# A change to a kernel

A Trainium2 kernel in Tile for eight cores. Each change is traced through the code before it is run; then its result is given, and at the end why.

## The inputs

From the reference program:

~~~python
D_MODEL = 1024
BATCH = 1
SEQ = 512
DEPTH = 1
N_BRANCH = 3
POOL_WINDOWS = (2, 4, 8, 16)
POOL_WIDTH = D_MODEL // 2
POOL_GROUP = POOL_WIDTH // len(POOL_WINDOWS)
CONV_WIDTH = D_MODEL // 2
CONV_K = 3
HEAD_DIM = 64
ATTN_GROUPS = ((128, 1), (512, 4), (2048, 16))
HEADS_PER_GROUP = 4
N_HEADS = HEADS_PER_GROUP * len(ATTN_GROUPS)
ATTN_WIDTH = N_HEADS * HEAD_DIM
ATTN_OUT = HEADS_PER_GROUP * HEAD_DIM
ATTN_BLOCK = 128
D_FF = 4 * D_MODEL
EPS = 1e-6
MASK_VALUE = -1e30
OFF_POOL = 0
OFF_CONV_B = OFF_POOL + POOL_WIDTH
OFF_CONV_C = OFF_CONV_B + CONV_WIDTH
OFF_CONV_X = OFF_CONV_C + CONV_WIDTH
OFF_Q = OFF_CONV_X + CONV_WIDTH
OFF_K = OFF_Q + ATTN_WIDTH
OFF_V = OFF_K + ATTN_WIDTH
OFF_GATE = OFF_V + ATTN_WIDTH
IN_COLS = OFF_GATE + N_BRANCH * D_MODEL
kernel_name = "hybrid_pool_conv_dilated_attn_block"
_drawn_inputs = setup_float32
def setup_float32(seed: int = 0) -> dict:
    key = jax.random.key(0)
    ks = jax.random.split(key, 17)
    L, D = DEPTH, D_MODEL
    def nrm(k, shape, fan_in):
        return jax.random.normal(k, shape, jnp.float32) * (fan_in ** -0.5)
    def gain(k, shape):
        return 1.0 + 0.02 * jax.random.normal(k, shape, jnp.float32)
    return {
        "x": jax.random.normal(ks[0], (BATCH, SEQ, D), jnp.float32),
        "norm_mix": gain(ks[1], (L, D)),
        "w_in": nrm(ks[2], (L, D, IN_COLS), D),
        "b_gate": 0.01 * jax.random.normal(ks[3], (L, N_BRANCH * D), jnp.float32),
        "pool_mix": nrm(ks[4], (L, len(POOL_WINDOWS), POOL_GROUP, POOL_GROUP), POOL_GROUP),
        "pool_scale": gain(ks[5], (L, POOL_WIDTH)),
        "conv_w": nrm(ks[6], (L, CONV_K, CONV_WIDTH), CONV_K),
        "q_gain": gain(ks[7], (L, HEAD_DIM)),
        "k_gain": gain(ks[8], (L, HEAD_DIM)),
        "w_pool_up": nrm(ks[9], (L, POOL_WIDTH, D), POOL_WIDTH),
        "w_conv_out": nrm(ks[10], (L, CONV_WIDTH, D), CONV_WIDTH),
        "w_attn_up": nrm(ks[11], (L, ATTN_OUT, D), ATTN_OUT),
        "w_o": nrm(ks[12], (L, D, D), D),
        "norm_mlp": gain(ks[13], (L, D)),
        "w_ff1": nrm(ks[14], (L, D, D_FF), D),
        "w_ff2": nrm(ks[15], (L, D_FF, D), D_FF),
    }
def setup_float32(seed=0):
    import zlib
    import numpy as np
    out = dict(_drawn_inputs(seed))
    spreads = {}
    factors = {'norm_mix': 2.752,
     'b_gate': 21.853,
     'pool_scale': 28.255,
     'q_gain': 30.061,
     'k_gain': 30.652,
     'norm_mlp': 12.317}
    for name, (base, spread) in spreads.items():
        noise = np.random.default_rng([zlib.crc32(name.encode()), seed]).standard_normal(out[name].shape)
        drawn = base * np.exp(spread * noise) if base else spread * noise
        out[name] = __import__('jax').numpy.asarray(drawn.astype(out[name].dtype))
    for name, factor in factors.items():
        out[name] = (out[name] * factor).astype(out[name].dtype)
    return out
def setup_inputs():
    return {k: jnp.asarray(v).astype(jnp.bfloat16) for k, v in setup_float32(0).items()}
~~~

## The kernel

This version passes the check below.

~~~python
import ml_dtypes
import numpy as np
import concourse.bass as bass
from concourse import mybir
BF = mybir.dt.bfloat16
F32 = mybir.dt.float32
F16 = mybir.dt.float16
ALU = mybir.AluOpType
AF = mybir.ActivationFunctionType
AX = mybir.AxisListType
ET = mybir.EngineType
GROUPS = [list(range(8))]
ALL = ("core_a", "core_b", "hbm")
NEG = -1e30
EPS = 1e-6
def input_shard_spec():
    return {
        "x": (None, ALL, None),
        "conv_w": (None, None, ALL),
        "w_pool_up": (None, None, ALL),
        "w_conv_out": (None, None, ALL),
        "w_attn_up": (None, None, ALL),
        "w_o": (None, None, ALL),
        "w_ff1": (None, None, ALL),
        "w_ff2": (None, None, ALL),
    }
def _constants():
    bf = ml_dtypes.bfloat16
    ident = np.eye(128, dtype=np.float32)
    l = np.arange(128)
    dl = l[:, None] - l[None, :]
    def m0(drho):
        rel = 4 * dl + drho
        return np.where((rel >= 0) & (rel <= 128), 0.0, NEG)
    m1 = np.where(dl >= 0, 0.0, NEG)
    m2 = np.where((dl >= 0) & (dl % 4 == 0), 0.0, NEG)
    tab = np.stack([m0(1), m0(0), m0(-1), m1, m2], 1)
    band = np.zeros((4, 128, 288), np.float32)
    for g in range(4):
        w = 2 ** (g + 1)
        s = np.arange(128)[:, None]
        t = np.arange(144)[None, :]
        inw = (t - s >= 0) & (t - s < w)
        first = inw / np.minimum(t + 1, w)
        rest = inw / w
        d = (t == s) * 1.0
        band[g, :, :144] = first - d
        band[g, :, 144:] = rest - d
    return ident.astype(bf), tab.reshape(128, 640).astype(bf), band.astype(bf)
def kernel(tc, ins, outs):
    nc = tc.nc
    out = outs[0]
    c_id, c_msk, c_band = (nc.inline_tensor(a, name=f"const{i}") for i, a in enumerate(_constants()))
    with (
        tc.sbuf_pool(name="w", bufs=1) as wp,
        tc.sbuf_pool(name="work", bufs=2) as sp,
        tc.psum_pool(name="mm", bufs=4) as pm,
        tc.psum_pool(name="tp", bufs=2) as pt,
        tc.psum_pool(name="sc", bufs=1) as ps,
    ):
        manual = tc.manual_schedule(engines={ET.PE, ET.Activation, ET.DVE, ET.Pool, ET.SP})
        manual.__enter__()
        ident = wp.tile([128, 128], BF, name="ident")
        xo = wp.tile([64, 1024], BF, name="xo")
        nc.sync.dma_start(out=xo[:], in_=ins["x"][0])
        vnm = wp.tile([8, 128], BF, name="vnm")
        nc.sync.dma_start(out=ident[:], in_=c_id[:, :])
        nc.gpsimd.dma_start(out=vnm[:], in_=ins["norm_mix"][0].rearrange("(a p) -> a p", p=128))
        wiq = ins["w_in"][0].rearrange("(a p) n -> p a n", p=128)
        wq = wp.tile([128, 8, 9, 64], BF, name="wq")
        pid_a = nc.scalar.partition_id()
        for g in range(3):
            nc.scalar.dma_start(out=wq[:, :, g, :], in_=wiq[:, :, bass.ds(2816 + g * 256 + (pid_a // 2) * 64, 64)])
        pid = nc.sync.partition_id()
        warm = wp.tile([128, 512], BF, name="warm")
        nc.vector.memset(warm[:], 0.0)
        epst = wp.tile([128, 1], F32, name="epst")
        nc.vector.memset(epst[:], EPS / 4096)
        onesb = wp.tile([128, 128], BF, name="onesb")
        nc.vector.memset(onesb[:], 1.0)
        oneh = wp.tile([1, 1], F16, name="oneh")
        nc.vector.memset(oneh[:], 1.0)
        scr = wp.tile([128, 1], F32, name="scr")
        nc.scalar.activation(scr[:], epst[:], AF.Sqrt)
        j = pid // 2
        par = pid % 2
        wcb = wp.tile([128, 8, 2, 64], BF, name="wcb")
        wxp = wp.tile([128, 8, 2, 64], BF, name="wxp")
        def head(base, g, slot):
            off = base + g * 256 + j * 64
            nc.sync.dma_start(out=wq[:, :, slot, :], in_=wiq[:, :, bass.ds(off, 64)])
        tab = wp.tile([128, 5, 128], BF, name="tab")
        msk = wp.tile([128, 2, 6, 128], BF, name="msk")
        band = wp.tile([128, 288], BF, name="band")
        wg = wp.tile([128, 3, 8, 128], BF, name="wg")
        mix = wp.tile([128, 4, 128], BF, name="mix")
        pup = wp.tile([128, 4, 128], BF, name="pup")
        wpc = wp.tile([128, 8, 128], BF, name="wpc")
        wat = wp.tile([128, 4, 128], BF, name="wat")
        wo = wp.tile([128, 8, 128], BF, name="wo")
        def gate_load(e):
            nc.sync.dma_start(out=wg[:, e], in_=wiq[:, :, bass.ds(4352 + e * 1024 + pid * 128, 128)])
        vec = wp.tile([32, 128], BF, name="vec")
        nc.gpsimd.memset(vec[:], 0.0)
        for row, v in ((26, "q_gain"), (27, "k_gain")):
            nc.sync.dma_start(out=vec[row : row + 1].rearrange("o (h f) -> o h f", h=2), in_=ins[v][:, :].unsqueeze(1).to_broadcast([1, 2, 64]))
        nc.sync.dma_start(out=vec[16:20, :], in_=ins["pool_scale"][0].rearrange("(a p) -> a p", p=128))
        nc.sync.dma_start(out=vec[23:26, 0:64], in_=ins["conv_w"][0])
        nmlp = ins["norm_mlp"][0].rearrange("(a p) -> a p", p=128)
        nc.sync.dma_start(out=vec[8:9, :], in_=nmlp[bass.ds(pid, 1), :])
        bg = ins["b_gate"][0].rearrange("(e n) -> e n", e=3)
        nc.sync.dma_start(out=vec[20:23, :], in_=bg[:, bass.ds(pid * 128, 128)])
        pid_v = nc.vector.partition_id()
        par_v = pid_v % 2
        ident2 = wp.tile([128, 128], BF, name="ident2")
        ue = wp.tile([64, 6, 128], BF, name="ue")
        nc.vector.memset(ue[:, 0:2, 0:1], 0.0)
        w1 = [wp.tile([128, 8, 256], BF, name=f"w1{h}") for h in range(2)]
        w1s = ins["w_ff1"][0].rearrange("(a p) n -> p a n", p=128)
        w2 = [wp.tile([128, 8, 2, 128], BF, name=f"w2{h}") for h in range(2)]
        w2s = ins["w_ff2"][0].rearrange("(r h p a) n -> h p r (a n)", r=8, h=2, a=2)
        def late(dst, src, mark):
            nc.gpsimd.memset(mark, 0.0)
            nc.sync.dma_start(out=dst, in_=src)
        hn = [wp.tile([128, 8, 4, 64], BF, name=f"hn{h}") for h in range(2)]
        rxa = wp.tile([128, 8, 64], F16, name="rxa")
        rsd = wp.tile([128, 8, 64], BF, name="rsd")
        pcs = wp.tile([128, 2, 2, 128], BF, name="pcs")
        pca = [wp.tile([128, 8, 256], BF, name=f"pca{r}") for r in range(2)]
        ys = [wp.tile([128, 128], BF, name=f"ys{r}") for r in range(2)]
        ya = [wp.tile([128, 8, 128], BF, name=f"ya{r}") for r in range(2)]
        ms = [wp.tile([128, 256], BF, name=f"ms{r}") for r in range(2)]
        ma = [wp.tile([128, 8, 256], BF, name=f"ma{r}") for r in range(2)]
        x1s = [wp.tile([128, 256], BF, name=f"x1s{r}") for r in range(2)]
        x1g = [wp.tile([128, 256], BF, name=f"x1g{r}") for r in range(2)]
        x1a = [wp.tile([128, 8, 256], BF, name=f"x1a{r}") for r in range(2)]
        sss = [wp.tile([128, 2], F32, name=f"sss{r}") for r in range(2)]
        ssa = [wp.tile([128, 8, 2], F32, name=f"ssa{r}") for r in range(2)]
        hid = [[wp.tile([128, 256], BF, name=f"hid{r}{m}") for m in range(4)] for r in range(2)]
        hida = [[wp.tile([128, 8, 256], BF, name=f"hida{r}{m}") for m in range(4)] for r in range(2)]
        fin = [wp.tile([128, 128], BF, name=f"fin{t}") for t in range(4)]
        fo = [wp.tile([128, 8, 128], BF, name=f"fo{t}") for t in range(4)]
        x1t = [wp.tile([128, 2, 128], BF, name=f"x1t{r}") for r in range(2)]
        shared = [*hn, rxa, rsd, *pca, *ya, *ma, *x1a, *ssa, *sum(hida, []), *fo]
        with tc.collective(replica_groups=GROUPS, shared_outs=[t[:] for t in shared], sems=31) as cc:
            sems = iter(cc.sems)
            def send(dst, src, **kw):
                s = next(sems)
                n = cc.remote_dma_broadcast_einops(dst, src, remote_sem=s, **kw)
                cc.wait_inc(s, n, acquire=[dst])
            AG = dict(repeat="R p f -> S p R f")
            mm = nc.tensor.matmul
            wps0 = pm.tile([128, 512], F32, name="wps0", tag="mm")
            def keep_warm(n, cols=256):
                for i in range(n):
                    mm(wps0[:, 0:cols], lhsT=warm[:, 0:128], rhs=warm[:, 0:cols], start=True, stop=True, skip_group_check=True)
            keep_warm(5, 512)
            tpa = pt.tile([128, 8, 64], BF, name="tpa", tag="tp")
            for k in range(8):
                nc.tensor.transpose(tpa[:, k, :], xo[:, 128 * k : 128 * k + 128], ident[0:64, 0:64])
            vnp = pm.tile([128, 8], BF, name="vnp", tag="mm")
            nc.tensor.transpose(vnp[:], vnm[:], ident[0:8, 0:8])
            gmix = wp.tile([128, 8], F32, name="gmix")
            nc.vector.tensor_copy(gmix[:], vnp[:])
            tpb = pt.tile([128, 8, 64], BF, name="tpb", tag="tp")
            for k in range(8):
                nc.tensor.transpose(tpb[:, k, :], xo[:, 128 * k : 128 * k + 128], ident[0:64, 0:64])
            xg = [wp.tile([128, 4, 64], BF, name=f"xg{h}") for h in range(2)]
            for h in range(2):
                nc.vector.tensor_tensor(xg[h][:].rearrange("p k (q l) -> p k q l", q=4), tpa[:, 4 * h : 4 * h + 4].rearrange("p k (l q) -> p k q l", q=4), gmix[:, 4 * h : 4 * h + 4].unsqueeze(2).unsqueeze(3).to_broadcast([128, 4, 4, 16]), ALU.mult)
                send(hn[h][:].rearrange("p R a b -> p R (a b)"), xg[h][:].rearrange("p a b -> p (a b)"), **AG)
            sqT = wp.tile([128, 8, 64], BF, name="sqT")
            nc.scalar.activation(sqT[:].rearrange("p k (q l) -> p k q l", q=4), tpb[:].rearrange("p k (l q) -> p k q l", q=4), AF.Square)
            ssp = pm.tile([128, 64], F32, name="ssp", tag="mm")
            for k in range(8):
                mm(ssp[:], lhsT=onesb[:], rhs=sqT[:, k], start=k == 0, stop=k == 7)
            rt = wp.tile([128, 64], F32, name="rt")
            nc.scalar.activation(rt[:], ssp[:], AF.Sqrt, bias=epst[:], scale=1.0 / (1024 * 4096))
            rxs = wp.tile([128, 64], F16, name="rxs")
            with nc.allow_low_precision(reason="11-bit row scales"):
                nc.vector.reciprocal(rxs[:], rt[:])
            send(rxa[:], rxs[:], **AG)
            xraw = wp.tile([128, 8, 64], BF, name="xraw")
            nc.scalar.copy(xraw[:].rearrange("p k (q l) -> p k q l", q=4), tpb[:].rearrange("p k (l q) -> p k q l", q=4))
            nc.vector.tensor_scalar(ident2[:], ident[:], 2.0, None, ALU.mult)
            keep_warm(3, 512)
            def cols(base, dst):
                nc.sync.dma_start(out=dst, in_=wiq[:, :, bass.ds(base + pid * 64, 64)])
            nc.gpsimd.memset(wxp[0:1, 0, 0, 0:1], 0.0)
            cols(1536, wxp[:, :, 0, :])
            cols(0, wxp[:, :, 1, :])
            for g in range(3):
                head(2048, g, 3 + g)
            nc.sync.dma_start(out=tab[:], in_=c_msk[:, :].rearrange("p (a b) -> p a b", a=5))
            nc.sync.dma_start(out=band[:], in_=c_band[bass.ds(j, 1)].rearrange("o p f -> (o p) f"))
            cols(1024, wcb[:, :, 0, :])
            cols(512, wcb[:, :, 1, :])
            for g in range(3):
                head(3584, g, 6 + g)
            gate_load(2)
            nc.sync.dma_start(out=mix[:], in_=ins["pool_mix"][0].rearrange("g c d -> c g d"))
            nc.sync.dma_start(out=pup[:], in_=ins["w_pool_up"][0].rearrange("(g p) n -> p g n", p=128))
            gate_load(0)
            nc.sync.dma_start(out=wat[0:64], in_=ins["w_attn_up"][0].rearrange("(a p) n -> p a n", p=64))
            nc.sync.dma_start(out=wpc[64:128], in_=ins["w_conv_out"][0].rearrange("(a p) n -> p a n", p=64))
            gate_load(1)
            pid_g = nc.gpsimd.partition_id()
            par_g = pid_g % 2
            for r in range(2):
                nc.gpsimd.tensor_copy(msk[:, r, 0:2], tab[:, 1 - r : 3 - r])
                nc.gpsimd.tensor_copy(msk[:, r, 2:4], tab[:, bass.ds(2 - 2 * par_g, 1)].to_broadcast([128, 2, 128]))
                nc.gpsimd.tensor_copy(msk[:, r, 4:6], tab[:, 3:5])
            hT = [wp.tile([128, 8, 2, 128], BF, name=f"hT{r}") for r in range(2)]
            for h in range(2):
                for q in range(2):
                    for r in range(2):
                        off = ((par_v if q == 0 else 1 - par_v) * 2 + r) * 16
                        nc.vector.tensor_copy(
                            hT[r][:, 4 * h : 4 * h + 4, q].rearrange("p k (R l) -> p k R l", l=16),
                            hn[h][:, :, :, bass.ds(off, 16)].rearrange("p R k l -> p k R l"),
                        )
            ebo = wp.tile([128, 4], F32, name="ebo")
            rxo = wp.tile([128, 4], F32, name="rxo")
            rxb = wp.tile([128, 512], F16, name="rxb")
            def own(r, k, q):
                return hT[r][:, k, q, :]
            vv = wp.tile([128, 2, 3, 2, 64], BF, name="vv")
            vo = wp.tile([128, 2, 2, 64], BF, name="vo")
            ss_t, rn_t = {}, {}
            def rms_sum(key, src, n):
                sq = sp.tile([128, n, 64], F32, name=f"qsq{n}")
                nc.scalar.activation(sq[:], src, AF.Square)
                ss = ss_t[key] = wp.tile([128, n], F32, name=f"ss{key}")
                nc.vector.tensor_reduce(ss[:], sq[:], AX.X, ALU.add)
            def rms_root(key, bias):
                ss = ss_t[key]
                for lo, hi, b in bias:
                    nc.scalar.activation(ss[:, lo:hi], ss[:, lo:hi], AF.Sqrt, bias=ebo[:, b : b + 1], scale=1.0 / 64)
            def rms_scale(key, dst, src, n):
                rn = wp.tile([128, n], F32, name=f"rn{key}")
                nc.vector.reciprocal(rn[:], ss_t[key][:])
                nc.vector.tensor_tensor(dst, src, rn[:].unsqueeze(2).to_broadcast([128, n, 64]), ALU.mult)
            nk = [wp.tile([128, 3, 64], BF, name=f"nk{r}") for r in range(2)]
            nq = [wp.tile([128, 3, 64], BF, name=f"nq{r}") for r in range(2)]
            no = wp.tile([128, 2, 64], BF, name="no")
            kall = wp.tile([128, 6, 128], BF, name="kall")
            qall = [wp.tile([128, 2, 128], BF, name=f"qall{r}") for r in range(2)]
            qk = [pm.tile([128, 3, 64], F32, name="qk", tag="mm") for r in range(2)]
            qo = pm.tile([128, 2, 64], F32, name="qo", tag="mm")
            for h in range(2):
                for r in range(2):
                    for k in range(4 * h, 4 * h + 4):
                        mm(qk[r][:], lhsT=own(r, k, 0), rhs=wq[:, k, 0:3, :], start=k == 0, stop=k == 7)
                for r in range(2):
                    for k in range(4 * h, 4 * h + 4):
                        mm(qo[:, r], lhsT=own(r, k, 1), rhs=wq[:, k, 0, :], start=k == 0 and r == 0, stop=k == 7, skip_group_check=True)
            nc.vector.tensor_copy(rxb[:].rearrange("c (q R l) -> c q R l", q=4, R=8), rxa[:].rearrange("c R (q l) -> c q R l", q=4))
            rms_sum("k0", qk[0][:], 3)
            rxt = pt.tile([128, 4], F32, name="rxt", tag="tp")
            for q in range(4):
                mm(rxt[:, q : q + 1], lhsT=rxb[0:1, 128 * q : 128 * q + 128], rhs=oneh[:], start=q == 0, stop=q == 3, skip_group_check=True)
            rms_sum("k1", qk[1][:], 3)
            vps = pt.tile([128, 32], BF, name="vps", tag="tp")
            nc.tensor.transpose(vps[:], vec[:], ident[0:32, 0:32])
            vt = wp.tile([128, 32], F32, name="vt")
            nc.vector.tensor_copy(vt[:], vps[:])
            gain = wp.tile([128, 1], F32, name="gain")
            nc.vector.scalar_tensor_tensor(gain[:], vt[:, 26:27], 0.125, vt[:, 27:28], ALU.mult, ALU.mult)
            for q in range(2):
                off = (par_v if q == 0 else 1 - par_v) * 2
                nc.vector.tensor_scalar(rxo[:, 2 * q : 2 * q + 2], rxt[:, bass.ds(off, 2)], 1.0 / 64, None, ALU.mult)
            ri = wp.tile([128, 4], F32, name="ri")
            nc.vector.reciprocal(ri[:], rxo[:])
            nc.vector.scalar_tensor_tensor(ebo[:], ri[:], EPS, ri[:], ALU.mult, ALU.mult)
            rms_sum("o", qo[:], 2)
            rms_root("k0", [(0, 3, 0)])
            rms_root("k1", [(0, 3, 1)])
            rms_root("o", [(0, 1, 2), (1, 2, 3)])
            rms_scale("k0", nk[0][:], qk[0][:], 3)
            rms_scale("k1", nk[1][:], qk[1][:], 3)
            rms_scale("o", no[:], qo[:], 2)
            def hk(k):
                return hn[k // 4][:, :, k % 4, :]
            def zmm(t, w, ks):
                for k in ks:
                    mm(t[:], lhsT=w(k), rhs=hk(k).rearrange("c R (q l) -> c q R l", q=4), start=k == 0, stop=k == 7)
            def nat(ap):
                return ap.rearrange("c (l p r) -> c r p l", p=2, r=2)
            def res(ap):
                return ap.rearrange("c (q l) -> c q l", q=4)
            def flat(ap):
                return ap.rearrange("p a b -> p (a b)")
            wx = lambda k: flat(wxp[:, k])
            wc = lambda k: flat(wcb[:, k])
            def turnq(r, copy):
                tq = pt.tile([128, 2, 128], BF, name="tq", tag="tp")
                nc.tensor.transpose(tq[:, 0], flat(nq[r][:, 0:2]), ident[:])
                nc.tensor.transpose(tq[:, 1], flat(nq[r][:, 1:3]), ident[:])
                copy(qall[r][:, 0], tq[:, 0])
                copy(qall[r][64:128, 1], tq[64:128, 1])
            pr, den, pT = {}, {}, {}
            def scores_mm(r):
                s = ps.tile([128, 1024], F32, name="s")
                mm(s[:, 0:512], lhsT=qall[r][0:64, 0, :], rhs=flat(kall[0:64, 0:4]), start=True, stop=True, skip_group_check=True)
                mm(s[:, 512:640], lhsT=qall[r][64:128, 0, :], rhs=kall[64:128, r, :], start=True, stop=False, skip_group_check=True)
                mm(s[:, 640:768], lhsT=qall[r][64:128, 1, :], rhs=kall[64:128, 4 + r, :], start=False, stop=True, skip_group_check=True)
                return s
            def softmax(r, s):
                nm = sp.tile([128, 1], F32, name="nm")
                sn = sp.tile([128, 768], F32, name="sn")
                nc.vector.tensor_tensor_reduce(
                    out=sn[:], in0=s[:, 0:768], in1=flat(msk[:, r]), scale=-1.0, scalar=3e38, op0=ALU.add, op1=ALU.min, accum_out=nm[:]
                )
                pr[r] = sp.tile([128, 768], BF, name="pr")
                den[r] = sp.tile([128, 1], F32, name="den")
                nc.scalar.activation(pr[r][:], sn[:], AF.Exp, bias=nm[:], scale=-1.0, accum_out=den[r][:])
            pn = {}
            def scale(r):
                rd = sp.tile([128, 1], F32, name="rd")
                nc.vector.reciprocal(rd[:], den[r][:])
                pn[r] = sp.tile([128, 768], BF, name="pn")
                nc.vector.tensor_scalar(pn[r][:], pr[r][:], rd[:], None, ALU.mult)
            def turn(r):
                tpp = pt.tile([128, 6, 128], BF, name="tpp", tag="tp")
                for i in range(6):
                    nc.tensor.transpose(tpp[:, i, :], pn[r][:, 128 * i : 128 * i + 128], ident[:])
                pT[r] = sp.tile([128, 6, 128], BF, name="pT")
                nc.scalar.copy(pT[r][:], tpp[:])
            def weigh(r):
                yp = pm.tile([128, 128], F32, name="yp", tag="mm")
                vs = [vv[:, 0, 0], vv[:, 1, 0], vo[:, 0], vo[:, 1], vv[:, r, 1], vv[:, r, 2]]
                for i in range(6):
                    mm(yp[:], lhsT=flat(vs[i]), rhs=pT[r][:, i, :], start=i == 0, stop=i == 5)
                nc.scalar.copy(ys[r][:], yp[:])
                send(ya[r][:], ys[r][:], **AG)
            zxp = pm.tile([128, 512], F32, name="z", tag="mm")
            zmm(zxp, wx, range(8))
            up = wp.tile([64, 512], BF, name="up")
            nc.vector.scalar_tensor_tensor(up[:].rearrange("c (l q) -> c q l", q=4), res(zxp[64:128]), 1.0 / 64, res(rxb[64:128]), ALU.mult, ALU.mult)
            xs = wp.tile([64, 512], BF, name="xs")
            nc.vector.scalar_tensor_tensor(xs[:], zxp[0:64], 1.0 / 64, rxb[0:64], ALU.mult, ALU.mult)
            qq = [pm.tile([128, 3, 64], F32, name="qq", tag="mm") for r in range(2)]
            def queries(r):
                for k in range(8):
                    mm(qq[r][:], lhsT=own(r, k, 0), rhs=wq[:, k, 3:6, :], start=k == 0, stop=k == 7)
            queries(0)
            tk = pt.tile([128, 6, 128], BF, name="tk", tag="tp")
            for r in range(2):
                nc.tensor.transpose(tk[:, r], flat(nk[r][:, 0:2]), ident[:])
                nc.tensor.transpose(tk[:, 4 + r], flat(nk[r][:, 1:3]), ident[:])
                nc.tensor.transpose(tk[0:64, 2 + r], no[:, r], ident[:])
            tu = pt.tile([128, 4, 64], BF, name="tu", tag="tp")
            for i in range(4):
                nc.tensor.transpose(tu[:, i, :], up[:, 128 * i : 128 * i + 128], ident[0:64, 0:64])
            queries(1)
            rms_sum("q0", qq[0][:], 3)
            nc.vector.tensor_scalar(kall[:, 0:2], tk[:, 0:2], gain[:], None, ALU.mult)
            rms_root("q0", [(0, 3, 0)])
            rms_scale("q0", nq[0][:], qq[0][:], 3)
            ut = wp.tile([128, 4, 64], BF, name="ut")
            nc.scalar.copy(ut[:], tu[:])
            rms_sum("q1", qq[1][:], 3)
            rms_root("q1", [(0, 3, 1)])
            nc.vector.tensor_scalar(kall[0:64, 2:4], tk[0:64, 2:4], gain[0:64], None, ALU.mult)
            nc.vector.tensor_scalar(kall[64:128, 4:6], tk[64:128, 4:6], gain[64:128], None, ALU.mult)
            rms_scale("q1", nq[1][:], qq[1][:], 3)
            nc.scalar.activation(scr[:], epst[:], AF.Exp)
            zcb = pm.tile([128, 512], F32, name="z", tag="mm")
            zmm(zcb, wc, range(0, 3))
            turnq(0, nc.vector.tensor_copy)
            pd = pm.tile([64, 512], F32, name="pd", tag="mm")
            for i in range(4):
                n = 144 if i < 3 else 128
                bo = 0 if i == 0 else 144
                mm(
                    pd[:, 128 * i : 128 * i + n], lhsT=ut[:, i, :], rhs=band[:, bo : bo + n],
                    start=i == 0, stop=i == 3, skip_group_check=True,
                )
            zmm(zcb, wc, range(3, 5))
            turnq(1, nc.scalar.copy)
            softmax(0, scores_mm(0))
            nc.scalar.copy(pcs[0:64], nat(pd[:]))
            zmm(zcb, wc, range(5, 8))
            cbn = wp.tile([128, 512], BF, name="cbn")
            nc.vector.scalar_tensor_tensor(cbn[:], zcb[:], 1.0 / 64, rxb[:], ALU.mult, ALU.mult)
            nc.vector.tensor_tensor(flat(ue[:, 2:6]), cbn[0:64], xs[:], ALU.mult)
            nc.vector.tensor_copy(ue[:, 0:2, 1:128], ue[:, 4:6, 0:127])
            def values(r):
                b = pm.tile([128, 3, 64], F32, name="qv", tag="mm")
                for k in range(8):
                    mm(b[:], lhsT=own(r, k, 0), rhs=wq[:, k, 6:9, :], start=k == 0, stop=k == 7)
                nc.scalar.activation(vv[:, r], b[:].unsqueeze(2).to_broadcast([128, 3, 2, 64]), AF.Copy, scale=rxo[:, r : r + 1])
            values(0)
            scale(0)
            s1 = scores_mm(1)
            values(1)
            turn(0)
            o = pm.tile([128, 2, 64], F32, name="qvo", tag="mm")
            for r in range(2):
                for k in range(8):
                    mm(o[:, r], lhsT=own(r, k, 1), rhs=wq[:, k, 6, :], start=k == 0 and r == 0, stop=k == 7 and r == 1, skip_group_check=True)
            for r in range(2):
                nc.scalar.activation(vo[:, r], o[:, r].unsqueeze(1).to_broadcast([128, 2, 64]), AF.Copy, scale=rxo[:, 2 + r : 3 + r])
            cv = wp.tile([64, 3, 4, 128], BF, name="cv")
            for i in range(3):
                nc.vector.tensor_scalar(cv[:, i], ue[:, i : i + 4], vt[0:64, 23 + i : 24 + i], None, ALU.mult)
            nc.vector.tensor_tensor(cv[:, 1], cv[:, 1], cv[:, 0], ALU.add)
            nc.vector.tensor_tensor(cv[:, 2], cv[:, 2], cv[:, 1], ALU.add)
            nc.vector.tensor_tensor(
                pcs[64:128].rearrange("c r p l -> c p r l"), cv[:, 2].rearrange("c (p r) l -> c p r l", p=2),
                cbn[64:128].rearrange("c (p r l) -> c p r l", p=2, r=2), ALU.mult,
            )
            tm = pt.tile([128, 4, 128], BF, name="tm", tag="tp")
            for g in range(4):
                nc.tensor.transpose(tm[:, g, :], mix[:, g, :], ident[:])
            mT = wp.tile([128, 4, 128], BF, name="mT")
            nc.scalar.copy(mT[:], tm[:])
            softmax(1, s1)
            send(rsd[:], xraw[:], rearrange="R p S f -> S p R f")
            nc.gpsimd.tensor_copy(wat[64:128], wat[0:64])
            pus = wp.tile([128, 4, 128], BF, name="pus")
            nc.gpsimd.tensor_tensor(pus[:], pup[:], vt[:, 16:20].unsqueeze(2).to_broadcast([128, 4, 128]), ALU.mult)
            bgh = wp.tile([128, 3], F32, name="bgh")
            nc.vector.tensor_scalar(bgh[:], vt[:, 20:23], 0.5, None, ALU.mult)
            ghalf = wp.tile([128, 1], F32, name="ghalf")
            nc.vector.tensor_scalar(ghalf[:], vt[:, 8:9], 0.5, None, ALU.mult)
            tg = {}
            def gate(r, e):
                z = pm.tile([128, 256], F32, name="zg", tag="mm")
                for k in range(8):
                    mm(z[:], lhsT=wg[:, e, k], rhs=hk(k).rearrange("c R (p r l) -> c r p R l", p=2, r=2)[:, r], start=k == 0, stop=k == 7)
                zn = sp.tile([128, 256], F32, name="zn")
                nc.vector.scalar_tensor_tensor(
                    zn[:].rearrange("c (p l) -> c p l", p=2), z[:].rearrange("c (p l) -> c p l", p=2), 1.0 / 64,
                    rxb[:].rearrange("c (p r l) -> c r p l", p=2, r=2)[:, r], ALU.mult, ALU.mult,
                )
                tg[r, e] = sp.tile([128, 256], BF, name=f"tg{e}")
                nc.scalar.activation(tg[r, e][:], zn[:], AF.Tanh, bias=bgh[:, e : e + 1], scale=0.5)
            def spread_pc(r):
                send(pca[r][:], pcs[:, r].rearrange("c p l -> c (p l)"), **AG)
            spread_pc(0)
            gate(0, 2)
            scale(1)
            weigh(0)
            spread_pc(1)
            late(wo[:], ins["w_o"][0].rearrange("(a p) n -> p a n", p=128), wo[0:1, 0, 0:1])
            gate(0, 0)
            for h in range(2):
                wps = pm.tile([64, 4, 128], F32, name="wps", tag="mm")
                for i in range(4):
                    R = 4 * h + i
                    mm(
                        wps[:, i, :], lhsT=mT[:, R // 2, 64 * (R % 2) : 64 * (R % 2) + 64], rhs=pus[:, R // 2, :], start=i == 0, stop=i == 3, skip_group_check=True
                    )
                nc.scalar.copy(wpc[0:64, 4 * h : 4 * h + 4], wps[:])
            gate(0, 1)
            def branches(r):
                za = [pm.tile([128, 128], F32, name="za", tag="mm") for p in range(2)]
                for i in range(4):
                    for p in range(2):
                        mm(za[p][:], lhsT=wat[64 * p : 64 * p + 64, i, :], rhs=ya[r][64 * p : 64 * p + 64, 2 * i + p, :], start=i == 0, stop=i == 3)
                mat = []
                for p in range(2):
                    mat.append(sp.tile([128, 128], BF, name=f"mat{p}"))
                    nc.vector.scalar_tensor_tensor(mat[p][:], tg[r, 2][:, 128 * p : 128 * p + 128], 1.0, za[p][:], ALU.add, ALU.mult)
                for p in range(2):
                    c = slice(128 * p, 128 * p + 128)
                    zp = pm.tile([128, 128], F32, name="zp", tag="mm")
                    zc = pm.tile([128, 128], F32, name="zc", tag="mm")
                    for R in range(8):
                        mm(zp[:], lhsT=wpc[0:64, R, :], rhs=pca[r][0:64, R, c], start=R == 0, stop=R == 7)
                        mm(zc[:], lhsT=wpc[64:128, R, :], rhs=pca[r][64:128, R, c], start=R == 0, stop=R == 7)
                    mp = sp.tile([128, 128], BF, name="mp")
                    mc = sp.tile([128, 128], BF, name="mc")
                    mpa = sp.tile([128, 128], BF, name="mpa")
                    nc.vector.scalar_tensor_tensor(mp[:], tg[r, 0][:, c], 1.0, zp[:], ALU.add, ALU.mult)
                    nc.vector.tensor_tensor(mpa[:], mp[:], mat[p][:], ALU.add)
                    nc.vector.scalar_tensor_tensor(mc[:], tg[r, 1][:, c], 1.0, zc[:], ALU.add, ALU.mult)
                    nc.vector.tensor_tensor(ms[r][:, c], mc[:], mpa[:], ALU.add)
                    send(ma[r][:, :, c], ms[r][:, c], **AG)
            def late_w2(h):
                late(w2[h][:].rearrange("p r a n -> p r (a n)"), w2s[h], w2[h][0:1, 0, 0, 0:1])
            zo_t = {}
            def residual(r):
                zo_t[r] = [pt.tile([128, 128], F32, name="zo", tag="tp")[:] for p in range(2)]
                for p in range(2):
                    mm(zo_t[r][p], lhsT=ident2[:], rhs=rsd[:].rearrange("c R (q l) -> c q R l", q=4)[:, 2 * p + r], start=True, stop=False, skip_group_check=True)
            def outproj(r):
                for p in range(2):
                    c = slice(128 * p, 128 * p + 128)
                    zo = zo_t[r][p]
                    for R in range(8):
                        mm(zo, lhsT=wo[:, R, :], rhs=ma[r][:, R, c], start=False, stop=R == 7, skip_group_check=True)
                    nc.scalar.activation(x1g[r][:, c], zo, AF.Copy, scale=ghalf[:])
                    send(x1a[r][:, :, c], x1g[r][:, c], **AG)
                    nc.vector.tensor_scalar(x1s[r][:, c], zo, 0.5, None, ALU.mult)
            sqx = wp.tile([128, 512], BF, name="sqx")
            def squares(r):
                nc.vector.tensor_tensor(sqx[:, 256 * r : 256 * r + 256], x1s[r][:], x1s[r][:], ALU.mult)
            def owncols(r):
                tx = pt.tile([128, 2, 128], BF, name="tx", tag="tp")
                for p in range(2):
                    nc.tensor.transpose(tx[:, p, :], x1s[r][:, 128 * p : 128 * p + 128], ident[:])
                nc.scalar.copy(x1t[r][:], tx[:])
            branches(0)
            late(w1[0][:], w1s[:, :, 0:256], w1[0][0:1, 0, 0:1])
            turn(1)
            gate(1, 2)
            weigh(1)
            late(w1[1][:], w1s[:, :, 256:512], w1[1][0:1, 0, 0:1])
            gate(1, 0)
            gate(1, 1)
            residual(0)
            outproj(0)
            late_w2(0)
            branches(1)
            late_w2(1)
            squares(0)
            owncols(0)
            r2 = wp.tile([128, 4], F32, name="r2")
            def ff1(r, m):
                f = pm.tile([128, 256], F32, name="f", tag="mm")
                for R in range(8):
                    mm(f[:], lhsT=w1[m // 2][:, R, m % 2 :: 2], rhs=x1a[r][:, R, :], start=R == 0, stop=R == 7)
                rl = sp.tile([128, 256], BF, name="rl")
                nc.scalar.activation(rl[:], f[:], AF.Relu)
                nc.vector.tensor_tensor(hid[r][m][:], rl[:], rl[:], ALU.mult)
            def spread(r, m):
                send(hida[r][m][:], hid[r][m][:], **AG)
            def rowsums(r):
                pss = pt.tile([128, 2], F32, name="pss", tag="tp")
                for p in range(2):
                    c = 256 * r + 128 * p
                    mm(pss[:, p : p + 1], lhsT=sqx[:, c : c + 128], rhs=onesb[:, 0:1], start=p == 0, stop=p == 1, skip_group_check=True)
                nc.vector.tensor_copy(sss[r][:], pss[:])
                send(ssa[r][:], sss[r][:], **AG)
            def rowscale(r):
                ssr = wp.tile([128, 2], F32, name=f"ssr{r}")
                nc.vector.tensor_reduce(ssr[:], ssa[r][:].rearrange("p a b -> p b a"), AX.X, ALU.add)
                nc.vector.tensor_scalar(ssr[:], ssr[:], 1.0 / 1024, EPS, ALU.mult, ALU.add)
                nc.vector.reciprocal(r2[:, 2 * r : 2 * r + 2], ssr[:])
            def ff2(t, n=1):
                r, p = t // 2, t % 2
                w = 128 // n
                for h in range(n):
                    c = slice(w * h, w * h + w)
                    f2 = pm.tile([128, w], F32, name="f2", tag="mm")
                    for m in range(4):
                        for R in range(8):
                            mm(f2[:], lhsT=hida[r][m][:, R, 128 * p : 128 * p + 128], rhs=w2[m // 2][:, R, m % 2, c], start=m + R == 0, stop=m + R == 10)
                    nc.vector.scalar_tensor_tensor(fin[t][:, c], f2[:], r2[:, t : t + 1], x1t[r][:, p, c], ALU.mult, ALU.add)
                    send(fo[t][:, :, c], fin[t][:, c], **AG)
            def store(t, eng=nc.sync):
                r, p = t // 2, t % 2
                orow = out[0].rearrange("(l rho) d -> rho l d", rho=4)[2 * p + r]
                eng.dma_start(out=orow, in_=fo[t][:].rearrange("p a b -> p (a b)"))
            ff1(0, 0)
            spread(0, 0)
            rowsums(0)
            residual(1)
            ff1(0, 1)
            ff1(0, 2)
            outproj(1)
            spread(0, 1)
            squares(1)
            spread(0, 2)
            ff1(0, 3)
            spread(0, 3)
            rowscale(0)
            owncols(1)
            rowsums(1)
            for m in range(4):
                ff1(1, m)
                spread(1, m)
            rowscale(1)
            ff2(0)
            ff2(1)
            store(0)
            ff2(2)
            store(1)
            ff2(3, 2)
            store(2, nc.gpsimd)
            store(3)
        manual.__exit__(None, None, None)
~~~

## The check

Each version is built for the chip and then run in the instruction-level simulator with its race detector on. The run must end, and the outputs must be finite and agree with the reference within bounds. A version can fail by a data race, a semaphore race, a deadlock, NaN or inf, wrong values, a read of memory that it has not written, or a refusal by the build. The simulator fills memory that was never written with NaN and refuses most reads of bytes that still belong to an earlier tile. Tile gives a tile its slot at its first write; tiles of one tag take their slots in the order in which the code first writes them, while other ready work may be reordered; a deadlock over slots is found when the kernel is built.

## Change 1, to the kernel above

~~~diff
--- before.py
+++ after.py
@@ -2,6 +2,7 @@
 import numpy as np
 import concourse.bass as bass
 from concourse import mybir
+from concourse.replica_groups import PhysicalAddress, get_dma_mask_from_physical, logical_to_physical_core_id
 BF = mybir.dt.bfloat16
 F32 = mybir.dt.float32
 F16 = mybir.dt.float16
@@ -141,6 +142,8 @@
         fin = [wp.tile([128, 128], BF, name=f"fin{t}") for t in range(4)]
         fo = [wp.tile([128, 8, 128], BF, name=f"fo{t}") for t in range(4)]
         x1t = [wp.tile([128, 2, 128], BF, name=f"x1t{r}") for r in range(2)]
+        for t in range(4):
+            nc.vector.memset(fo[t][:], 0.0)
         shared = [*hn, rxa, rsd, *pca, *ya, *ma, *x1a, *ssa, *sum(hida, []), *fo]
         with tc.collective(replica_groups=GROUPS, shared_outs=[t[:] for t in shared], sems=31) as cc:
             sems = iter(cc.sems)
@@ -517,6 +520,17 @@
             late_w2(1)
             squares(0)
             owncols(0)
+            def gather(dst, src):
+                sem = next(sems)
+                for arm in tc.SwitchCoreId([ET.Pool], n=128):
+                    base = arm.logical - arm.logical % 8
+                    rank = arm.logical - base
+                    phys = [logical_to_physical_core_id(base + r, arm.node_id_4) for r in range(8)]
+                    pa = PhysicalAddress.from_phys(phys[0], node_id=arm.node_id_4)
+                    masks = [get_dma_mask_from_physical(p, phys[0]) for p in phys]
+                    cc.remote_dma(dst[:, rank, :], src, remote_sem=sem, pid=pa.pnc, routing_id=pa.rid, dma_engine_mask=masks[rank])
+                    if rank == 0:
+                        cc.wait_inc(sem, sum(bin(m).count("1") for m in masks), acquire=[dst])
             r2 = wp.tile([128, 4], F32, name="r2")
             def ff1(r, m):
                 f = pm.tile([128, 256], F32, name="f", tag="mm")
@@ -549,7 +563,7 @@
                         for R in range(8):
                             mm(f2[:], lhsT=hida[r][m][:, R, 128 * p : 128 * p + 128], rhs=w2[m // 2][:, R, m % 2, c], start=m + R == 0, stop=m + R == 10)
                     nc.vector.scalar_tensor_tensor(fin[t][:, c], f2[:], r2[:, t : t + 1], x1t[r][:, p, c], ALU.mult, ALU.add)
-                    send(fo[t][:, :, c], fin[t][:, c], **AG)
+                gather(fo[t][:], fin[t][:])
             def store(t, eng=nc.sync):
                 r, p = t // 2, t % 2
                 orow = out[0].rearrange("(l rho) d -> rho l d", rho=4)[2 * p + r]
~~~

### Trace

1. Hunks in order.
 - Import: adds `PhysicalAddress`, `get_dma_mask_from_physical` and `logical_to_physical_core_id`; no buffer is touched.
 - Setup: `nc.vector.memset(fo[t][:], 0.0)` for t = 0..3, each tile [128, 8, 128] bf16, on DVE, before `tc.collective`.
 - New `gather(dst, src)`: takes one semaphore, opens `tc.SwitchCoreId([ET.Pool], n=128)`, issues one `cc.remote_dma` per arm, and issues `cc.wait_inc` only in arms with `rank == 0`.
 - `ff2`: the broadcast `send(fo[t][:, :, c], fin[t][:, c], **AG)` inside the `h` loop goes; `gather(fo[t][:], fin[t][:])` after the loop replaces it. `store` is unchanged.

2. Semaphore supply. The old sends are `hn` 2, `rxa` 1, `rsd` 1, `pca` 2, `ya` 2, `ma` 4, `x1a` 4, `ssa` 2, `hida` 8. That makes 26. The old `ff2` took 1+1+1+2 = 5, total 31, equal to `sems=31`. The new `ff2` takes 4, total 30. `next(sems)` cannot run out, and one semaphore is left unused. `sem = next(sems)` stands outside the arm loop, so all arms of one gather share a semaphore and four gathers use four distinct ones. No two gathers can fill each other's count.

3. Shapes. `fo[t][:]` is [128, 8, 128]; `dst[:, rank, :]` is [128, 128] for rank 0..7. `fin[t][:]` is [128, 128]. For `arm.logical` = 0, base is 0 and rank 0; for 5, base 0 and rank 5; for 127, base 120 and rank 7. The slice stays inside the tile, and its partitions come from dim 0. Both sides are bf16 in SBUF, so no cast or transpose is asked of the DMA.

4. Is `fin[3]` complete when it is sent? `ff2(3, 2)` has w = 64; h = 0 writes columns 0:64 and h = 1 writes 64:128, both through DVE `scalar_tensor_tensor`. The `gather` line is dedented out of `for h`, so it is issued once after both writes and names all of `fin[t]`. Tile orders the reading DMA after both DVE writes through the tile's access history. For t = 0..2, n = 1 and there is a single write. No half is missed.

5. The new memsets. Are they legal, and can they land on top of a remote write? DVE writing SBUF bf16 is legal. The lines stand before `tc.collective`, whose `shared_outs` lists every `fo` tile, so the collective's ready signalling covers these buffers after their local write. A peer's `fin` is also reached only after `hn`, `rxa`, `ma`, `ssa` and `hida` data from core 0, whose producing DVE work stands behind the memsets in core 0's in-order DVE queue. The zeros therefore come before any arriving slice. No new tile is allocated, so space does not grow.

6. Count on rank 0. Each rank r sends with `masks[r]`, computed from `phys[r]` and `phys[0]`. Rank 0 waits for the sum of set bits over all eight masks. If each engine in a mask adds one, as the Trainium skill's DMA page describes for participating engines, the full sum is reached only when every engine of all eight ranks has delivered. An intermediate value would not tell which bytes had landed, but this wait asks for the whole sum. The inside of `remote_dma` is not printed, so its exact increment is not guessed at; the two expressions use the same masks. `acquire=[dst]` ties the following `store(t)` to this wait on core 0.

7. Deadlock on Pool? In code order Pool meets gather 0, gather 1, gather 2, gather 3, then `store(2, nc.gpsimd)`. Suppose rank 0's Pool holds at gather 0 until eight slices arrive. Those slices need `hida[0]`, `w2`, `r2` and `x1t` on the peers; all `spread` calls and `late_w2` precede `ff2(0)` in the code, and the last `memset` marks on Pool from `late` also precede it. Peers wait for nothing that core 0 emits after gather 0. No cycle appears.

8. Where does the data go? `pa = PhysicalAddress.from_phys(phys[0], ...)` and `pid=pa.pnc, routing_id=pa.rid` give the target for every arm: rank 0 alone. Core 0 receives `fo[t][:, 0..7, :]`, eight slices, the full row. Core 3 issues its slice towards core 0 and receives nothing. The removed `send` with `repeat="R p f -> S p R f"` was the only writer of `fo` on core 3, other than the new memset.

9. What does core 3 then do? `store(t, ...)` is unconditional on every core: `eng.dma_start(out=orow, in_=fo[t][:]...)`. It is not under the rank test. Does it read unwritten memory? No: the memset filled `fo[t]` with 0.0, so the read is defined and finite. Does it race with an arrival? No arrival targets core 3's `fo`. The DMA writes zeros over rows 4l + 2p + r of core 3's `out`. With t = 0, p = 0 and r = 0 the rows are 0, 4, ..., 508; t = 1..3 cover the remaining rows. All 512 rows are zero on cores 1 to 7.

10. Is that output used? `input_shard_spec` shards inputs only. The kernel before the change writes the complete [512, 1024] result on every core, so every core's `out` is a full copy of the output. Nothing printed restricts the comparison to rank 0. Which replicas the comparison reads is left out. If the copies of cores 1..7 count, or if those cores share the destination with core 0, zeros stand against a non-zero residual-plus-MLP result. The mismatch would be whole-tensor, not a rounding matter.

11. Remaining places. `store(2, nc.gpsimd)` follows gather 3 on the same queue; on core 0 it reads `fo[2]` after that tile's wait. `fin[t]` is not rewritten afterwards, so the outgoing DMA's source is stable. Whether the builder accepts `wait_inc` inside only some arms, or a collective semaphore that some cores never wait on, is decided by unseen lines.

12. Weighing. Semaphore supply, shapes, source completeness, memset order and Pool progress all close. The certain effect is that seven of eight cores store zeros where each used to store the result. That is finite, race-free and defined, so it would be met as wrong values. The main route to a pass is a comparison that takes core 0's copy only; there the riskiest access would be the `fo[t]` read in `store`, closed by `cc.wait_inc(..., acquire=[dst])`. The forecast is wrong values on the replicas of ranks 1 to 7.

Verdict before the run: it gives wrong values (chance of passing: 35 in 100).

### Result

The version passed the check.

## Why change 1 passed

A near version read memory that it had not written, or went out of bounds:

~~~text
concourse.bass_interp.WorkerFailure: Worker process crashed during simulation: 2 (exit code 1), 4 (exit code 1), 5 (exit code 1), 6 (exit code 1), 7 (exit code 1), 8 (exit code 1)
Worker 2 raised RuntimeError: Attempt to read data for sbuf tensor fo0_208 (id: 78) accessed memory that's uninitialized
(The other workers' errors are in this exception's `raised`, and on stderr.)
~~~

From that version to this one:

~~~diff
--- before.py
+++ after.py
@@ -143,4 +143,6 @@
         fo = [wp.tile([128, 8, 128], BF, name=f"fo{t}") for t in range(4)]
         x1t = [wp.tile([128, 2, 128], BF, name=f"x1t{r}") for r in range(2)]
+        for t in range(4):
+            nc.vector.memset(fo[t][:], 0.0)
         shared = [*hn, rxa, rsd, *pca, *ya, *ma, *x1a, *ssa, *sum(hida, []), *fo]
         with tc.collective(replica_groups=GROUPS, shared_outs=[t[:] for t in shared], sems=31) as cc:
~~~

The easiest break is on the seven ranks that receive nothing. `gather` aims every arm at `phys[0]`, so only rank 0's `fo[t]` gets slices, yet `store` reads `fo[t][:]` on every core. The near version differs only by lacking `nc.vector.memset(fo[t][:], 0.0)`. Its worker 2 stopped on uninitialized `fo0`. The message does not name the reader; the only instruction in the printed code that reads `fo[0]` is the DMA in `store(0)`. With the memset those ranks store defined zeros.

Rank 0 holds the full result. Eight arms write `dst[:, rank, :]` for ranks 0 to 7, and the total `sum(bin(m).count("1") for m in masks)` covers all eight masks. `cc.wait_inc` only declares the count; `acquire=[dst]` makes rank 0's later read of `fo[t]` in `store` wait for it. The move of the call out of `for h` loses nothing, since `fin[3]` is whole after both halves. The zeros precede rank 0's own sends in DVE code order, and the peers' slices are computed from what those sends carry, so the zeros do not overwrite arrivals.

Ranks 1 to 7 store zeros and the check still passed, so their copies evidently did not count against the result. That is inferred from the pass; no printed line states it. A chip run was not run.

The trace in hindsight. Step 12 went wrong. Step 10 is true as far as it goes: it said "Nothing printed restricts the comparison to rank 0" and left open which replicas count; step 12 then treated the zeros as a fault that "would be met as wrong values". The zeros on seven ranks are certain, but the mismatch was only conditional. The printed design pointed the other way: `phys[0]` as sole target, `if rank == 0` around the wait, and a zero fill whose one use is to make the other ranks' stores defined. Together they describe a result delivered on rank 0 alone.

Step 7 supposed that "rank 0's Pool holds at gather 0". `cc.wait_inc` without `block_collective=True` holds no engine, so that hold does not exist; the conclusion of no cycle stands. Step 11 left the rank-only `wait_inc` open; arms may announce different totals, and the join pads the others. The counts 26, 31 and 30, the shapes and the row map recount correctly.

To carry over. When a broadcast becomes a gather to one rank while every rank still stores the buffer, check that the other ranks' buffers are initialized before that store, and keep a value mismatch on those ranks conditional until it is known that their copies are compared.
